# A change to a kernel

A Trainium2 kernel in Tile. Each change is traced through the code before it is run; then its result is given, and at the end why.

## The inputs

From the reference program:

~~~python
D_MODEL = 2048
BATCH = 1
SEQ = 256
DEPTH = 1
MIX_WIDTH = D_MODEL
POOL_WIDTH = MIX_WIDTH // 2
RWKV_WIDTH = MIX_WIDTH - POOL_WIDTH
POOL_WINDOWS = (2, 4, 8, 16)
N_POOL_GROUPS = len(POOL_WINDOWS)
POOL_GROUP = POOL_WIDTH // N_POOL_GROUPS
HEAD_SIZE = 64
N_RWKV_HEADS = RWKV_WIDTH // HEAD_SIZE
D_DECAY_LORA = 64
D_AAA_LORA = 64
D_MV_LORA = 32
D_GATE_LORA = 160
D_FF = 4 * D_MODEL
D_PLE = 256
NORM_EPS = 1e-6
GN_EPS = 64e-5
SHIFT_WIDTH = 3 * RWKV_WIDTH + D_DECAY_LORA + D_AAA_LORA + D_GATE_LORA
IN_WIDTH = POOL_WIDTH + SHIFT_WIDTH
kernel_name = "hymba_pool_rwkv7_hybrid"
_drawn_inputs = setup_inputs
def setup_inputs(seed: int = 0) -> dict:
    key = jax.random.key(seed)
    ks = iter(jax.random.split(key, 40))
    f32 = jnp.float32
    def nrm(shape, scale):
        return jax.random.normal(next(ks), shape, f32) * scale
    def unif(shape, lo, hi):
        return jax.random.uniform(next(ks), shape, f32, minval=lo, maxval=hi)
    L, Lm1, D, R = DEPTH, DEPTH - 1, D_MODEL, RWKV_WIDTH
    return {
        "x": nrm((BATCH, SEQ, D), 1.0),
        "p": nrm((DEPTH, BATCH, SEQ, D_PLE), 1.0),
        "attn_norm": 1.0 + nrm((L, D), 0.02),
        "w_in": nrm((L, D, IN_WIDTH), D ** -0.5),
        "mu_shift": unif((L, SHIFT_WIDTH), 0.0, 1.0),
        "w_vres_dn": nrm((Lm1, D, D_MV_LORA), D ** -0.5),
        "mu_vres": unif((Lm1, D_MV_LORA), 0.0, 1.0),
        "v0": nrm((Lm1, R), 0.5),
        "v_up": nrm((Lm1, D_MV_LORA, R), D_MV_LORA ** -0.5),
        "pool_w": nrm((L, N_POOL_GROUPS, POOL_GROUP, POOL_GROUP), POOL_GROUP ** -0.5),
        "pool_scale": 0.5 + nrm((L, POOL_WIDTH), 0.1),
        "w0": unif((L, R), -4.0, 1.0),
        "w_up": nrm((L, D_DECAY_LORA, R), D_DECAY_LORA ** -0.5),
        "a0": nrm((L, R), 0.3),
        "a_up": nrm((L, D_AAA_LORA, R), D_AAA_LORA ** -0.5),
        "g_up": nrm((L, D_GATE_LORA, R), D_GATE_LORA ** -0.5),
        "k_k": 0.85 + nrm((L, R), 0.05),
        "k_a": 1.0 + nrm((L, R), 0.05),
        "r_k": nrm((L, N_RWKV_HEADS, HEAD_SIZE), 0.1),
        "gn_g": 1.0 + nrm((L, R), 0.02),
        "gn_b": nrm((L, R), 0.02),
        "w_out": nrm((L, MIX_WIDTH, D), MIX_WIDTH ** -0.5),
        "mlp_norm": 1.0 + nrm((L, D), 0.02),
        "w_ffn_up": nrm((L, D, D_FF), D ** -0.5),
        "w_ffn_down": nrm((L, D_FF, D), D_FF ** -0.5),
        "ple_norm": 1.0 + nrm((L, D), 0.02),
        "w_ple_gate": nrm((L, D, D), D ** -0.5),
        "w_ple_proj": nrm((L, D_PLE, D), D_PLE ** -0.5),
        "final_norm": 1.0 + nrm((D,), 0.02),
    }
def setup_inputs(seed=0):
    import zlib
    import numpy as np
    out = dict(_drawn_inputs(seed))
    spreads = {}
    factors = {'attn_norm': 3.654,
     'k_k': 47.686,
     'k_a': 2.773,
     'gn_g': 155.484,
     'gn_b': 165.842,
     'mlp_norm': 10.407,
     'ple_norm': 200.0,
     'final_norm': 20.332,
     'p': 8.0,
     'pool_scale': 6.216,
     'w_ple_gate': 8.0,
     'w_ple_proj': 8.0}
    for name, (base, spread) in spreads.items():
        noise = np.random.default_rng([zlib.crc32(name.encode()), seed]).standard_normal(out[name].shape)
        drawn = base * np.exp(spread * noise) if base else spread * noise
        out[name] = __import__('jax').numpy.asarray(drawn.astype(out[name].dtype))
    for name, factor in factors.items():
        out[name] = (out[name] * factor).astype(out[name].dtype)
    return out
~~~

## The kernel

This version passes the check below. Parts that the changes do not touch are left out, as marked.

~~~python
import math
from contextlib import ExitStack
import concourse.bass as bass
import concourse.tile as tile
from concourse import mybir
from concourse._compat import with_exitstack
from concourse.masks import make_block_diagonal, make_identity, make_upper_triangular
F32 = mybir.dt.float32
F32R = mybir.dt.float32r
AF = mybir.ActivationFunctionType
ALU = mybir.AluOpType
AX = mybir.AxisListType
PSUM = bass.MemoryType.PSUM
T = 256
D = 2048
# ... lines 16 to 24 left out
for _n, _c in (
    ("attn_norm", 16), ("mlp_norm", 16), ("ple_norm", 16),
    ("mu_r", 8), ("mu_k", 8), ("mu_v", 8), ("mu_wag", 3),
# ... lines 28 to 34 left out
def trunk(
# ... lines 36 to 46 left out
    w_out: bass.AP,
# ... lines 48 to 53 left out
):
    nc = tc.nc
    const = ctx.enter_context(tc.tile_pool(name="const", bufs=1))
    wp = ctx.enter_context(tc.tile_pool(name="wp", bufs=3))
# ... lines 58 to 63 left out
    def mm_bank(name):
        if more:
            turns["mm"] += 1
            if turns["mm"] % 4 == 0:
                return more[0].tile([128, 512], F32, tag="mmx", name=name)
        return psm.tile([128, 512], F32, tag="mm", name=name)
# ... lines 70 to 133 left out
        return wp.tile([128, 1024], dt, tag=tag, name=name)
    def load_raw(src, n, name):
        raw = ring("raw", F32, f"raw_{name}")
# ... lines 137 to 139 left out
        wh, wl = ring("wh", F32R, f"wh_{name}"), ring("wl", F32R, f"wl_{name}")
# ... lines 141 to 148 left out
    def prod_cols(banks, tiles, wh, wl, ah, al, first, last, ct0=0):
        for ct, c0 in enumerate(tiles, ct0):
            o = banks[ct // 2][:, (ct % 2) * T : (ct % 2 + 1) * T]
# ... lines 152 to 155 left out
    def prod_toks(banks, wh, wl, ah, al, first, last, tts=(0, 1), n=512):
        for tt in tts:
            a_h, a_l = ah[:, tt * 128 : (tt + 1) * 128], al[:, tt * 128 : (tt + 1) * 128]
            o = banks[tt][:, 0:n]
# ... lines 160 to 162 left out
    def gemm_cols(src, acts, name, consume, hooks=()):
        banks = [mm_bank(f"{name}_b{i}") for i in range(2)]
# ... lines 165 to 167 left out
        for kp in range(nkp):
# ... lines 169 to 171 left out
            for a, (wh, wl) in enumerate(split_w(raw, f"{name}_{kp}")):
                parts.append((kp * 2 + a, wh, wl))
# ... lines 174 to 176 left out
            for group in groups:
                for half in range(2):
                    for k, wh, wl in group:
                        ah, al = acts(k)
                        for ct in (2 * half, 2 * half + 1):
                            prod_cols(banks[half : half + 1], (ct * 128,), wh, wl, ah, al, k == 0, k == 2 * nkp - 1, ct % 2)
                            yield 0.36
            parts = []
        consume(banks)
    def gemm_toks(src, acts, name, consume, kps=None, hooks=(), banks=None, begin=True, end=True):
        banks = [mm_bank(f"{name}_b{i}") for i in range(2)] if banks is None else banks
        kps = list(range(src.shape[0])) if kps is None else kps
        hooks = dict(hooks)
        for i, kp in enumerate(kps):
            if kp in hooks:
                hooks[kp]()
            raw = load_raw(src[kp].rearrange("p a n -> p (a n)"), 1024, f"{name}_{kp}")
            ws = split_w(raw, f"{name}_{kp}")
            order_ = [(a, tt) for a in range(2) for tt in range(2)]
            if i == 0:
                order_.sort(key=lambda at: at[1])
            for a, tt in order_:
                k = kp * 2 + a
                a_ = acts(k)
                ah, al = a_ if isinstance(a_, tuple) else (a_[:, 0, :], a_[:, 1, :])
                prod_toks(banks, *ws[a], ah, al, begin and i + a == 0, end and i == len(kps) - 1 and a == 1, (tt,))
                yield 0.68
        if end:
            consume(banks)
# ... lines 206 to 222 left out
    def fill(us):
        while us > 0 and queue:
            us -= advance()
    def finish(gen):
        while any(g is gen for g in queue):
            advance()
    def queued(gen):
        queue.append(gen)
        return gen
    def run(gen):
        for _ in gen:
            pass
    def a8(slot, name, dt=F32):
        return act.tile([128, 2048], dt, tag=f"a{slot}", name=name)
    def rms_stat(srcs, name):
        s4 = const.tile([128, 2, 2], F32, tag="s4", bufs=2, name=f"s4_{name}")
        for tt in range(2):
# ... lines 240 to 252 left out
    hT_h = [a8(2 + i, f"hTh{i}", F32R) for i in range(2)]
    hT_l = [a8(4 + i, f"hTl{i}", F32R) for i in range(2)]
# ... lines 255 to 257 left out
    rp = rctx.enter_context(tc.tile_pool(name="rp", bufs=1))
    def e4(tag):
        return rp.tile([128, 4, T], F32, tag=tag, name=f"{tag}_t")
# ... lines 261 to 282 left out
    xq = [rp.tile([128, 2, 4, T], F32, tag="AR", bufs=2, name=f"xq{i}") for i in range(2)]
# ... lines 284 to 289 left out
    def squares(q):
        xr_ = xq[q // 2][:, q % 2]
        sq = rp.tile([128, 4, T], F32, tag=f"q{q}", name=f"sqx{q}")
        nc.vector.tensor_tensor(sq, xr_, xr_, op=ALU.mult)
        nc.vector.tensor_tensor(sq[:, 0:2], sq[:, 0:2], sq[:, 2:4], op=ALU.add)
        nc.vector.tensor_tensor(sq[:, 0], sq[:, 0], sq[:, 1], op=ALU.add)
        return sq
    def load_wag(tag, k0, n, eng=nc.sync):
        wr = rp.tile([128, n, 288], F32, tag=tag, name=f"wag{k0}")
# ... lines 299 to 301 left out
        for tt in range(2):
# ... lines 303 to 318 left out
    load_wags(nc.sync, ("zv", 12, 2), ("BK", 14, 2))
    sums = []
    with tc.high_priority(20000):
        for q in range(4):
            sums.append(squares(q))
# ... lines 324 to 327 left out
    for tt in range(2):
# ... lines 329 to 336 left out
    with tc.high_priority(30000):
# ... lines 338 to 341 left out
        dgs = rp.tile([128, 2, 128], F32, tag="gu", name="dgs")
        for tt in range(2):
# ... lines 344 to 349 left out
    def normed(*groups):
        with tc.high_priority(20000):
            xs, hs = [], []
            for k0, n in groups:
                xh = xg[k0 // 4][:, k0 % 4 : k0 % 4 + n]
                nc.vector.tensor_tensor(xh, xh, s_bc.unsqueeze(1).to_broadcast([128, n, T]), op=ALU.mult)
                xs.append(flat(xh))
                hs.append((k0 // 8, slice(k0 % 8 * T, (k0 % 8 + n) * T)))
# ... lines 358 to 366 left out
    def wag_out():
        wagS = rp.tile([128, 576], F32, tag="SC", bufs=2, name="wagS")
        for tt in range(2):
            nc.scalar.activation(wagS[:, tt * 288 : (tt + 1) * 288], wag_banks[tt][:, 0:288], AF.Copy, scale=rs1[:, tt : tt + 1])
        tb, tb2 = rw_bank("wagT"), rw_bank("wagT2")
        for tt in range(2):
# ... lines 373 to 385 left out
    def z_product(i, tag, mu_name, gi, hooks=()):
        box = []
        def consume(banks):
            dst = e4(tag)
            for p in range(4):
                c = PARAM_COLS[mu_name] - m0 + 4 * gi + p
                with tc.high_priority(30000):
                    shift_evac(dst[:, p, :], banks[p // 2][:, p % 2 * T : (p % 2 + 1) * T], col(mu_name, 4 * gi + p), omu[:, c : c + 1])
            box.append(dst)
        return box, queued(gemm_cols(w_in[i + gi], hT, f"{tag}{gi}", consume, hooks))
    def pair_tile(tag, name, **kw):
        t_ = rp.tile([128, 2, 512], F32R, tag=tag, name=name, **kw)
# ... lines 398 to 408 left out
    def head_spread(src, name):
        banks = [rw_bank(f"{name}{p}")[:, 0:T] for p in range(4)]
        for p in range(4):
            r = slice(p * 32, (p + 1) * 32)
            nc.tensor.matmul(banks[p], hsel[r], src[r], start=True, stop=True)
        return banks
# ... lines 415 to 418 left out
    ybuf = a8(1, "ybuf")
# ... lines 420 to 426 left out
    pcs = rp.tile([128, 2, 4, 4], F32, tag="pc", name="pcs")
    def rwkv_lora(gi):
        raw = rp.tile([128, 512], F32, tag="tF", name=f"wa{gi}")
        nc.sync.dma_start(raw, wa_up[:, gi * 512 : (gi + 1) * 512])
        st = {}
        sg, aa = e4("tA"), e4("tD")
        for half in range(2):
            if half:
                fill(0.7)
# ... lines 436 to 452 left out
        st.update(P=P, EI=EI, aa=aa, pc=pc)
        return st
    def rwkv_k(gi, st, zk):
        P, EI, aa = st["P"], st["EI"], st["aa"]
        sq, kkn, k2 = e4("tF"), e4("tB"), e4("tE")
        with tc.high_priority(30000):
            for p in range(4):
                nc.scalar.activation(sq[:, p, :], zk[:, p, :], AF.Square, scale=col("k_k", 4 * gi + p))
        nc.scalar.activation(warm, sq[:, 3, 0:1], AF.Sqrt)
        fill(6.4)
        nb = head_sums(sq, "kkn", 8)
        rn = rp.tile([128, 32], F32, tag="rn", name=f"rn{gi}")
        rnq = rp.tile([128, T], F32, tag="sq", name=f"rnq{gi}")
# ... lines 466 to 472 left out
        fill(4.6)
# ... lines 474 to 484 left out
        AR = rp.tile([128, 4, 4, 2, 64], F32, tag="AR", bufs=2, name=f"AR{gi}")
        BK = rp.tile([128, 4, 4, 2, 64], F32, tag="BK", name=f"BK{gi}")
# ... lines 487 to 492 left out
        nc.vector.tensor_tensor(slot(BK, a_slot[gi]), v3(bb), v3(EI), op=ALU.mult)
        nc.vector.tensor_tensor(slot(BK, r_slot[gi]), v3(k2), v3(EI), op=ALU.mult)
# ... lines 495 to 498 left out
        st.update(k2=k2, AR=AR, BK=BK)
    def rwkv_r(gi, st, zr):
        P, AR, k2 = st["P"], st["AR"], st["k2"]
# ... lines 502 to 512 left out
        st["rk"] = rk
    def rwkv_scores(gi, st, cs=(0, 1, 2, 3)):
        AR, BK = st["AR"], st["BK"]
        if 0 in cs:
            st["SC"] = rp.tile([128, 2, 4, 8, 64], F32, tag="SC", bufs=2, name=f"SC{gi}")
        SC = st["SC"]
        cm = (cmask, cmask1)[gi].rearrange("s (k t) -> s k t", k=2)
        for c in cs:
            if c:
                fill(2.6)
# ... lines 523 to 537 left out
    def rwkv_sources(gi, st):
        BK, pc = st["BK"], st["pc"]
# ... lines 540 to 543 left out
        fill(5.0)
        if gi:
            q2, q3 = (rp.tile([128, n, 4, 128], F32, tag=tg, name=f"BKt1{tg}") for tg, n in (("q2", 2), ("q3", 1)))
            BKt = [q2[:, 0], q2[:, 1], q3[:, 0]]
        else:
            b3 = rp.tile([128, 3, 4, 128], F32, tag="BKt", name="BKt0")
            BKt = [b3[:, c] for c in range(3)]
        for c in range(3):
            b = rw_bank("bkt")
            for p in range(4):
                nc.tensor.transpose(b[:, p * 128 : (p + 1) * 128], BK[:, p, c].rearrange("p i t -> p (i t)"), ident)
            nc.scalar.activation(BKt[c].rearrange("s p j -> s (p j)"), b, AF.Copy)
        st["BKt"] = BKt
    def solved(gi, st):
        return st["SC"][:, a_slot[gi]].rearrange("s c h t -> s (c h) t")
    def inverse(sts):
        AT, X, tmp = (
            rp.tile([128, 32, 32], F32, tag=tg, name=nm) for nm, tg in (("AT", "tB"), ("X", "tD"), ("tmp", "tE"))
        )
        parts = [(solved(gi, st), slice(gi * 64 + q * 32, gi * 64 + q * 32 + 32), slice(q * 32, q * 32 + 32))
                 for gi, st in enumerate(sts) for q in range(2)]
        for a_, r, t_ in parts:
            nc.scalar.activation(tmp[r], a_[r, :, t_], AF.Copy)
        nc.gpsimd.memset(X, 0.0)
        nc.gpsimd.memset(X.rearrange("u j t -> u (j t)")[:, ::33], 1.0)
        yield
        for hf in range(2):
            h = slice(hf * 16, hf * 16 + 16)
            nc.vector.transpose(AT.rearrange("u s t -> u t s")[:, h], tmp.rearrange("s u t -> s t u")[:, h])
            yield
        for k in range(31):
            n, m = k + 1, 31 - k
            t_ = tmp.rearrange("u j t -> u (j t)")[:, 0 : n * m].rearrange("u (j t) -> u j t", t=m)
            nc.vector.tensor_tensor(
                t_, X[:, 0:n, k : k + 1].to_broadcast([128, n, m]),
                AT[:, k, n:32].unsqueeze(1).to_broadcast([128, n, m]), op=ALU.mult,
            )
            nc.vector.tensor_tensor(X[:, 0:n, n:32], X[:, 0:n, n:32], t_, op=ALU.add)
            yield
        T1G = rp.tile([128, 32, 32], F32, tag="tB", name="T1G")
        for hf in range(2):
            h = slice(hf * 16, hf * 16 + 16)
            nc.vector.transpose(T1G.rearrange("t u j -> t j u")[:, h], X[:, h])
            yield
        for hf in range(2):
            h = slice(hf * 16, hf * 16 + 16)
            nc.vector.transpose(tmp.rearrange("j u t -> j t u")[:, h], X.rearrange("u j t -> u t j")[:, h])
            yield
        for a_, r, t_ in parts:
            nc.scalar.activation(a_[r, :, t_], tmp[r], AF.Copy)
        sts[0]["T1G"] = T1G
        yield
    def rwkv_merge(sts):
        T1G = sts[0]["T1G"]
        pairs = [(solved(gi, st), slice(gi * 64, gi * 64 + 32), slice(gi * 64 + 32, gi * 64 + 64)) for gi, st in enumerate(sts)]
        for hf in range(2):
            b = rw_bank("gm")
            for u in range(16):
                uu = hf * 16 + u
                for a_, top, low in pairs:
                    nc.tensor.matmul(b[low, u * 32 : u * 32 + 32], a_[top, uu, 32:64], T1G[top, uu, :], start=True, stop=True)
            for a_, top, low in pairs:
                nc.scalar.activation(T1G[low, hf * 16 : hf * 16 + 16].rearrange("t u j -> t (u j)"), b[low, :], AF.Copy)
        fill(2.6)
        for hf in range(2):
            b = rw_bank("qm")
            for u in range(16):
                uu = hf * 16 + u
                for a_, top, low in pairs:
                    nc.tensor.matmul(b[top, u * 32 : u * 32 + 32], T1G[low, uu, :], a_[low, uu, 32:64], start=True, stop=True)
            for a_, top, low in pairs:
                nc.scalar.activation(
                    a_[top, hf * 16 : hf * 16 + 16, 32:64], b[top, :].rearrange("j (u t) -> j u t", t=32), AF.Copy
                )
    def bonus_sums(gi, st):
        nb = head_sums(st["rk"], "bsum", 1)
        st["bs"] = rp.tile([128, T], F32, tag="sq", name=f"bs{gi}")
        with tc.high_priority(30000):
            nc.scalar.activation(st["bs"], nb, AF.Copy)
    def bonus(st, zv):
        bon = st["rk"]
        for p, b in enumerate(head_spread(st["bs"], "bon")):
            with tc.high_priority(30000):
                nc.vector.tensor_tensor(bon[:, p, :], b, zv[:, p, :], op=ALU.mult)
    def rwkv_values(gi, st, zv):
        bonus(st, zv)
        if gi:
            uv = a8(0, "UV1").rearrange("s (c h i) -> s c h i", c=4, h=8)
            UV = [uv[:, c] for c in range(4)]
        else:
            uvs = [rp.tile([128, 2, 8, 64], F32, tag=f"q{i}", name=f"UV0_{i}") for i in range(2)]
            UV = [uvs[c // 2][:, c % 2] for c in range(4)]
        for tt in range(2):
            b = rw_bank("vt")
            for p in range(4):
                nc.tensor.matmul(b[:, p * 128 : (p + 1) * 128], zv[:, p, tt * 128 : (tt + 1) * 128], cen, start=True, stop=True)
            for i in range(2):
                nc.scalar.activation(flat3(UV[2 * tt + i])[v_rows[gi]], b[i * 64 : (i + 1) * 64, :], AF.Copy)
        st["UV"] = UV
    def rwkv_core(sts):
        Rs = rp.tile([128, 2, 8, 64], F32, tag="tD", name="R")
        yss = [rp.tile([128, 2, 8, 64], F32, tag=tg, name=f"ys{gi}") for gi, tg in enumerate(("tE", "zv"))]
        SCs, UVs, ARs, BKts = ([st[k] for st in sts] for k in ("SC", "UV", "AR", "BKt"))
        def half(b, rows, part):
            return b[rows, part * 256 : part * 256 + 256]
        def direct(bs, c, p):
            for e in range(2):
                for gi in range(2):
                    h = 2 * p + e
                    nc.tensor.matmul(
                        half(bs[e], u_rows[gi], 0)[:, p * 64 : p * 64 + 64],
                        SCs[gi][v_rows[gi], a_slot[gi], c, h, :], UVs[gi][c][v_rows[gi], h, :],
                        start=p == 0, stop=c == 0, skip_group_check=True,
                    )
        def through_state(c, cur, bs, part):
            for p in range(4):
                for gi, e in ((0, 0), (1, 1), (1, 0), (0, 1)):
                    r = slice(e * 64, e * 64 + 64)
                    nc.tensor.matmul(
                        half(bs[e], (u_rows, v_rows)[part][gi], part)[:, p * 64 : p * 64 + 64],
                        ARs[gi][r, p, c, (a_slot, r_slot)[part][gi], :], cur[r, gi, p, :],
                        start=False, stop=False, skip_group_check=True,
                    )
        def by_parity(t_):
            return t_.rearrange("s (p e) i -> s e p i", e=2)
        def quarter(b):
            return b.rearrange("s (p i) -> s p i", i=64)
        bs = [rw_bank(f"dy{e}") for e in range(2)]
        for p in range(4):
            direct(bs, 0, p)
        norms = []
        for c in range(4):
            cur, nxt = states[c % 2], states[(c + 1) % 2]
            if c > 0:
                through_state(c, cur, bs, 0)
            R = Rs[:, c % 2]
            with tc.high_priority(30000):
                for e in range(2):
                    nc.scalar.activation(by_parity(R)[:, e], quarter(half(bs[e], slice(0, 128), 0)), AF.Copy)
                if 0 < c < 3:
# ... lines 684 to 690 stand in the diff
                for gi in range(2):
                    nc.tensor.matmul(
                        us[u_rows[gi], h * 64 : h * 64 + 64], SCs[gi][u_rows[gi], a_slot[gi], c, h, :], R[u_rows[gi], h, :],
                        start=True, stop=True,
                    )
                if c < 3 and h % 2:
                    direct(bn, c + 1, h // 2)
# ... lines 698 to 704 stand in the diff
                        e, p = h % 2, h // 2
                        o = gi * 256 + p * 64
                        nc.tensor.matmul(
                            us[e * 64 : e * 64 + 64, o : o + 64], BKts[gi][c][:, p, e * 64 : e * 64 + 64], UVs[gi][c][:, h, :],
                            start=True, stop=True,
                        )
                add = us.rearrange("j (g p i) -> j g p i", g=2, i=64)
                with tc.high_priority(30000):
                    if c == 0:
                        nc.scalar.activation(nxt, add, AF.Copy)
                    else:
                        nc.vector.tensor_tensor(nxt, nxt, add, op=ALU.add)
            for h in range(8):
                p, e = h // 2, h % 2
                for gi in range(2):
                    nc.tensor.matmul(
                        half(bs[e], v_rows[gi], 1)[:, p * 64 : p * 64 + 64], SCs[gi][:, r_slot[gi], c, h, :], UVs[gi][c][:, h, :],
                        start=False, stop=True, skip_group_check=True,
                    )
            for gi in range(2):
                rows = slice(c % 2 * 64, c % 2 * 64 + 64)
                for e in range(2):
# ... lines 727 to 733 stand in the diff
    def flat3(t_):
        return t_.rearrange("s h i -> s (h i)")
    def group_norm(gi, tt, ysb):
        with tc.high_priority(25000):
            vs = rp.tile([128, 8], F32, tag="gv", bufs=2, name=f"gv{gi}{tt}")
            sq = rp.tile([128, 8, 64], F32, tag="sq", name=f"sqy{gi}{tt}")
            nc.scalar.activation(sq, ysb, AF.Square)
            nc.vector.tensor_reduce(vs, sq, axis=AX.X, op=ALU.add)
            nc.scalar.activation(vs, vs, AF.Sqrt, bias=eps_g, scale=1.0 / 64.0)
            nc.vector.reciprocal(vs, vs)
            nc.vector.tensor_tensor(ysb, ysb, vs.unsqueeze(2).to_broadcast([128, 8, 64]), op=ALU.mult)
        return ysb
    def group_out(gi, tt, ysb, YT):
        b = rw_bank("yt")
        for p in range(4):
            nc.tensor.transpose(b[:, p * 128 : (p + 1) * 128], flat3(ysb)[:, p * 128 : (p + 1) * 128], ident)
        for p in range(4):
            nc.scalar.activation(
                YT[:, p, tt * 128 : (tt + 1) * 128], b[:, p * 128 : (p + 1) * 128], AF.Identity,
                scale=col("gn_g", 4 * gi + p), bias=col("gn_b", 4 * gi + p),
            )
    def gate_load(gi):
        raw = rp.tile([128, 768], F32, tag="gu", name=f"gu{gi}")
        nc.sync.dma_start(raw[:, 0:512], g_up[0:128, gi * 512 : (gi + 1) * 512])
        for half in range(2):
            c0 = gi * 512 + half * 256
            nc.sync.dma_start(raw[half * 32 : half * 32 + 32, 512:768], g_up[128:160, c0 : c0 + 256])
        return raw
    def rwkv_gates(raw):
        banks = [rw_bank("gt") for half in range(2)]
        for p in range(4):
            o = banks[p // 2][:, p % 2 * T : (p % 2 + 1) * T]
            nc.tensor.matmul(o, raw[:, p * 128 : (p + 1) * 128], zg, start=p % 2 == 0, stop=False, skip_group_check=True)
        for j in range(2):
            for half in range(2):
                r = slice(half * 32, half * 32 + 32)
                nc.tensor.matmul(
                    banks[half][:, j * T : (j + 1) * T], raw[r, 512 + j * 128 : 640 + j * 128], zg2[r],
                    start=False, stop=True, skip_group_check=True,
                )
        return banks
    def rwkv_out(YT, bon, banks, mg):
        yf = flat(YT)
        for half in range(2):
            hs = slice(half * 512, (half + 1) * 512)
            nc.vector.tensor_tensor(yf[:, hs], yf[:, hs], flat(bon)[:, hs], op=ALU.add)
            nc.vector.tensor_tensor(yf[:, hs], yf[:, hs], banks[half], op=ALU.mult)
            split_sb(mg[:, hs], mg[:, 1024 + half * 512 : 1536 + half * 512], yf[:, hs])
    def pool_in(i, banks):
        zt = rp.tile([128, 2, 512], F32, tag="zr" if i else "zk", name=f"zt{i}")
        with tc.high_priority(30000):
            for tt in range(2):
                nc.scalar.activation(zt[:, tt], banks[tt], AF.Copy)
        return zt
    def pool_chunk(i, zt):
        ds_ = []
        for wi in range(2):
            g = 2 * i + wi
            bank = rw_bank(f"pd{g}")
            for ct in range(2):
                c = slice(wi * 256 + ct * 128, wi * 256 + ct * 128 + 128)
                nc.tensor.matmul(
                    bank[:, ct * T : ct * T + 144], zt[:, 0, c], wband[:, g, 0:144],
                    start=ct == 0, stop=False, skip_group_check=True,
                )
                nc.tensor.matmul(
                    bank[:, ct * T + 128 : ct * T + T], zt[:, 1, c], wband[:, g, 144:272],
                    start=False, stop=True, skip_group_check=True,
                )
            dh, dl = pair_tile((("tA", "tC"), ("q0", "q1"))[i][wi], f"d{g}")
            split_sb(dh, dl, bank)
            ds_.append([t_.rearrange("p (a t) -> p a t", a=2) for t_ in (dh, dl)])
        return ds_
    def pool_weights(i):
        praw = load_raw(pool_w[i].rearrange("p w k n -> p (w k n)"), 1024, f"pw{i}")
        t_ = rp.tile([128, 2, 2, 512], F32R, tag=("BK", "AR")[i], bufs=1 + i, name=f"pws{i}")
        for wi in range(2):
            split_sb(t_[:, wi, 0], t_[:, wi, 1], praw[:, wi * 512 : (wi + 1) * 512])
        return [(t_[:, wi, 0], t_[:, wi, 1]) for wi in range(2)]
    def pool_mix(i, ds_, pws):
        mp = a8((2, 5)[i], f"mp{i}", F32R)
        with tc.high_priority(30000):
            for wi in range(2):
                wh, wl = pws[wi]
                g = 2 * i + wi
                dh, dl = ds_[wi]
                bank = rw_bank(f"pm{g}")
                for k in range(2):
                    prod_cols([bank], (k * 256, k * 256 + 128), wh, wl, dh[:, k, :], dl[:, k, :], k == 0, k == 1)
                for ct in range(2):
                    j = 2 * wi + ct
                    src = bank[:, ct * T : (ct + 1) * T]
                    h_ap = mp[:, j * T : (j + 1) * T]
                    nc.scalar.activation(h_ap, src, AF.Copy, scale=col("pool_scale", 2 * g + ct))
                    nc.vector.scalar_tensor_tensor(
                        mp[:, 1024 + j * T : 1024 + (j + 1) * T], src, col("pool_scale", 2 * g + ct), h_ap.bitcast(F32),
                        op0=ALU.mult, op1=ALU.subtract,
                    )
# ... lines 832 to 840 stand in the diff
    p_zp1 = queued(gemm_toks(w_in[1], hT, "zp1", lambda banks: pool.append(pool_in(1, banks))))
    def mix(k):
        m, j = mixes[k // 4], k % 4
        return m[:, j * T : (j + 1) * T], m[:, 1024 + j * T : 1024 + (j + 1) * T]
    def residual(banks, n):
        for tt in range(2):
            xs = xr[tt][:, n * 512 : (n + 1) * 512]
            with tc.high_priority(30000):
                nc.vector.tensor_tensor(xs, banks[tt], xs, op=ALU.add)
    fill(3.0)
    wag_out()
    fill(14.0)
    st0 = rwkv_lora(0)
    finish(p_zk0)
    wband = make_bands()
    rwkv_k(0, st0, zk0[0])
    finish(p_zr0)
    rwkv_r(0, st0, zr0[0])
    fill(7.0)
# ... lines 860 to 869 stand in the diff
    rwkv_r(1, st1, zr1[0])
    fill(7.0)
    rwkv_scores(1, st1)
# ... lines 873 to 878 stand in the diff
    fill(4.0)
    rwkv_values(1, st1, zv1[0])
    while beside:
        fill(1.0)
# ... lines 883 to 905 stand in the diff
        if gi == 0:
            gu = gate_load(1)
# ... lines 908 to 916 stand in the diff
    extra.append(fp)
    more.append(ctx.enter_context(tc.tile_pool(name="psx", bufs=1, space=PSUM)))
    psw = ctx.enter_context(tc.tile_pool(name="psw", bufs=2, space=PSUM))
    def wide_bank(name):
        return psw.tile([128, 2, 512], F32, tag="wide", name=name)
    def gemm_wide(src, acts, name, consume):
        for half in range(2):
            bank = wide_bank(f"{name}_w{half}")
            for kq in range(4):
                raw = load_raw(src[half, kq].rearrange("p a n -> p (a n)"), 1024, f"{name}{half}_{kq}")
                for a, (wh, wl) in enumerate(split_w(raw, f"{name}{half}_{kq}")):
                    for b in range(2):
                        k = kq * 4 + 2 * a + b
                        hl = acts(k)
                        for ct in range(2):
                            c = slice(b * 256 + ct * 128, b * 256 + ct * 128 + 128)
                            nc.tensor.matmul(
                                bank[:, ct, :].rearrange("p (s t) -> p s t", s=2), wh[:, c], hl,
                                start=k == 0, stop=False, skip_group_check=True,
                            )
                            nc.tensor.matmul(
                                bank[:, ct, 0:T], wl[:, c], hl[:, 0, :], start=False, stop=k == 15, skip_group_check=True
                            )
            consume(half, bank)
    def transposed(name):
        hl = fp.tile([128, 2, NK, T], F32R, tag="h2", name=name)
        h, l = hl[:, 0], hl[:, 1]
        def part(norm, n):
            for j2 in range(2 * n, 2 * n + 2):
                if j2 % 2 == 0:
                    b = wide_bank(f"{name}t")
                for jj in range(2):
                    j = 2 * j2 + jj
                    for tt in range(2):
                        nc.tensor.transpose(
                            b[:, j2 % 2, jj * T + tt * 128 : jj * T + (tt + 1) * 128], xr[tt][:, j * 128 : (j + 1) * 128], ident
                        )
                for jj in range(2):
                    j = 2 * j2 + jj
                    src = b[:, j2 % 2, jj * T : (jj + 1) * T]
                    nc.scalar.activation(h[:, j, :], src, AF.Copy, scale=col(norm, j))
                    nc.vector.scalar_tensor_tensor(
                        l[:, j, :], src, col(norm, j), h[:, j, :].bitcast(F32), op0=ALU.mult, op1=ALU.subtract
                    )
# ... lines 961 to 971 stand in the diff
        ss2 = rms_stat(xr, "n2")
        nc.vector.tensor_scalar(s2, ss2, 1.0 / D, NORM_EPS, op0=ALU.mult, op1=ALU.add)
        nc.vector.reciprocal(s2, s2)
    kept = []
    keep_at = ["yd"] * 5 + ["a5", "ys", "th"]
    def keep():
        kp = len(kept)
        where = keep_at[kp]
        raw = load_raw(w_gate[3, kp].rearrange("p a n -> p (a n)"), 1024, f"gk{kp}")
        if where == "a5":
            w = a8(5, f"gk{kp}", F32R)
            wh, wl = w[:, 0:1024], w[:, 1024:2048]
        else:
            bufs = {"yd": 10, "ys": 2, "th": 2}[where]
            wh, wl = (fp.tile([128, 1024], F32R, tag=where, bufs=bufs, name=f"gk{kp}{c}") for c in "hl")
        for a in range(2):
            nc.scalar.activation(wh[:, a * 512 : (a + 1) * 512], raw[:, a * 512 : (a + 1) * 512], AF.Copy)
        nc.vector.tensor_tensor(wl, raw, wh.bitcast(F32), op=ALU.subtract)
        kept.append([(wh[:, c : c + 512], wl[:, c : c + 512]) for c in (0, 512)])
    SEVEN = (2, 4, 7, 9, 11, 13)
    F_A11, F_A12, F_A22, F_S1, F_S3, F_S2, F_S4 = range(7)
    def mm(o, l, r, first, last):
        nc.tensor.matmul(o, l, r, start=first, stop=last, skip_group_check=True)
    def mm3(o, a, w, first, last):
        (a_h, a_l), (w_h, w_l) = a, w
        mm(o, a_h, w_h, first, False)
        mm(o, a_h, w_l, False, False)
        mm(o, a_l, w_h, False, last)
    def square_plain(src, pr):
        d = fp.tile([128, 1024], F32R, tag="yd", bufs=10, name=f"yd{pr}")
        split_sb(d[:, 0:512], d[:, 512:1024], src)
        def block(i, j):
            o = j * T + i * 128
            return d[:, o : o + 128], d[:, 512 + o : 512 + o + 128]
        return block
    def square_seven(src, pr, q):
        if q < 4:
            y = a8((0, 1, 2, 5)[q], f"ys{pr}", F32R)[:, 0:1792]
        else:
            y = fp.tile([128, 1792], F32R, tag="ys", bufs=2, name=f"ys{pr}")
        yh, yl = (y[:, c : c + 896].rearrange("p (f t) -> p f t", t=128) for c in (0, 896))
        k1t0, k1t1, k2t0, k2t1 = (src[:, c * 128 : (c + 1) * 128] for c in range(4))
        sf = fp.tile([128, 4, 128], F32, tag="u", bufs=3, name=f"sf{pr}")
        nc.vector.tensor_tensor(sf[:, 0], k1t1, k2t1, op=ALU.add)
        nc.vector.tensor_tensor(sf[:, 1], k1t0, k1t1, op=ALU.subtract)
        nc.vector.tensor_tensor(sf[:, 2], sf[:, 0], k1t0, op=ALU.subtract)
        nc.vector.tensor_tensor(sf[:, 3], k2t0, sf[:, 2], op=ALU.subtract)
        tok0 = src.rearrange("p (k t) -> p k t", k=2)[:, :, 0:128]
        split_sb(yh[:, 0:2], yl[:, 0:2], tok0)
        split_sb(yh[:, 2], yl[:, 2], k2t1)
        split_sb(yh[:, 3:7], yl[:, 3:7], sf)
        return lambda f: (yh[:, f], yl[:, f])
    def weights_seven(ra, rb, name):
        b11, b21, b12, b22 = ra[:, 0:512], ra[:, 512:1024], rb[:, 0:512], rb[:, 512:1024]
        t = [fp.tile([128, 1024], F32, tag="t", bufs=2, name=f"t{i}_{name}") for i in range(2)]
        th = [fp.tile([128, 1024], F32R, tag="th", bufs=2, name=f"th{i}_{name}") for i in range(2)]
        tl = [fp.tile([128, 1024], F32R, tag="tl", bufs=2, name=f"tl{i}_{name}") for i in range(2)]
        ha, hb = (ring("wh", F32R, f"w7h{i}_{name}") for i in range(2))
        la, lb = (ring("wl", F32R, f"w7l{i}_{name}") for i in range(2))
        with tc.high_priority(20000):
            nc.scalar.activation(ha, ra, AF.Copy)
            nc.vector.tensor_tensor(la, ra, ha.bitcast(F32), op=ALU.subtract)
            nc.vector.tensor_tensor(t[0][:, 0:512], b12, b11, op=ALU.subtract)
            nc.vector.tensor_tensor(t[0][:, 512:1024], b22, b12, op=ALU.subtract)
            nc.scalar.activation(hb[:, 512:1024], b22, AF.Copy)
            nc.vector.tensor_tensor(lb[:, 512:1024], b22, hb[:, 512:1024].bitcast(F32), op=ALU.subtract)
            nc.scalar.activation(th[0], t[0], AF.Copy)
            nc.vector.tensor_tensor(t[1][:, 0:512], b22, t[0][:, 0:512], op=ALU.subtract)
            nc.vector.tensor_tensor(t[1][:, 512:1024], b21, t[1][:, 0:512], op=ALU.subtract)
            nc.vector.tensor_tensor(tl[0], t[0], th[0].bitcast(F32), op=ALU.subtract)
            nc.scalar.activation(th[1], t[1], AF.Copy)
            nc.vector.tensor_tensor(tl[1], t[1], th[1].bitcast(F32), op=ALU.subtract)
        def half(h_, l_, c):
# ... lines 1045 to 1050 left out
    def sweep(src, acts, np_, name, residual_, hooks=()):
        hooks = dict(hooks)
        p2, p3, p4, d22 = (mm_bank(f"{name}_{q}") for q in ("p2", "p3", "p4", "d22"))
# ... lines 1054 to 1095 left out
    def scaled_residual(n, tt, src):
        xs = xr[tt][:, n * 512 : (n + 1) * 512]
        with tc.high_priority(30000):
            nc.vector.scalar_tensor_tensor(xs, src, s2[:, tt : tt + 1], xs, op0=ALU.mult, op1=ALU.add)
    def ffn_half(hf):
        acts = []
        for i in range(8):
            f = hf * 8 + i
            def square(bi, bank):
# ... lines 1105 to 1110 left out
                if pr in SEVEN:
                    acts.append(square_seven(r, f"{hf}_{pr}", SEVEN.index(pr)))
                else:
                    acts.append(square_plain(r, f"{hf}_{pr}"))
# ... lines 1115 to 1125 left out
    pp = [a8(1 + tt, f"pp{tt}") for tt in range(2)]
    for n in range(4):
        def copy_out(banks):
            for tt in range(2):
                nc.scalar.activation(pp[tt][:, n * 512 : (n + 1) * 512], banks[tt], AF.Copy)
        run(gemm_toks(w_proj[n], lambda k: (ph[:, k * T : (k + 1) * T], pl[:, k * T : (k + 1) * T]), f"pp{n}", copy_out))
        h3_part("ple_norm", n)
    fn = a8(0, "fn")
    nc.sync.dma_start(fn, fnorm.partition_broadcast(128))
    rs3 = rms_inv(rms_stat(xr, "n3"), "n3")
# ... lines 1136 to 1139 left out
    def gated(tt, n0, n, slot, src, last=False):
# ... lines 1141 to 1147 left out
        nc.vector.tensor_tensor(xr[tt][:, ns], xr[tt][:, ns], pr, op=ALU.add)
        if last:
            nc.vector.tensor_tensor_reduce(
                pr, xr[tt][:, ns], xr[tt][:, ns], 1.0 / D, pre[:, tt : tt + 1], op0=ALU.mult, op1=ALU.add,
# ... lines 1152 to 1154 left out
        nc.scalar.activation(pr, xr[tt][:, ns], AF.Square, scale=D**-0.5, accum_out=ss4[:, tt, slot : slot + 1])
        if n0 + n == (1536, 1792)[tt]:
            nc.vector.tensor_reduce(pre[:, tt : tt + 1], ss4[:, tt], axis=AX.X, op=ALU.add)
        nc.vector.tensor_tensor(xr[tt][:, ns], xr[tt][:, ns], fn[:, ns], op=ALU.mult)
    def gated_both(n):
        return lambda banks: [gated(tt, n * 512, 512, n, banks[tt]) for tt in range(2)]
    for n in range(3):
        run(gemm_toks(w_gate[n], h3, f"gt{n}", gated_both(n), None, {kp: keep for kp in ((1, 3, 5) if n < 2 else (1, 3))}))
    def kept_product(tt, c0, n, name):
        bank = mm_bank(name)
# ... lines 1165 to 1173 left out
    def final(tt, cut):
# ... lines 1175 to 1178 left out
        x_ = xr[tt]
# ... lines 1180 to 1193 left out
def _layout(i):
# ... lines 1195 to 1221 left out
    return {
# ... lines 1223 to 1231 left out
        "w_out": panels(a["w_out"][0]),
# ... lines 1233 to 1238 left out
def kernel(**inputs):
# ... lines 1240 to 1246 left out
    for name, v in _layout(inputs).items():
        v = _np.ascontiguousarray(v)
        arrays[f"in_{name}_dram"] = v
        args.append(nc.dram_tensor(f"in_{name}_dram", v.shape, _mybir.dt.from_np(v.dtype), kind="ExternalInput").ap())
    args.append(nc.dram_tensor("out_0_dram", (T, D), _mybir.dt.float32, kind="ExternalOutput").ap())
# ... lines 1252 to 1255 left out
~~~

## The check

Each version is built for the chip and then run in the instruction-level simulator with its race detector on. The run must end, and the outputs must be finite and agree with the reference within bounds. A version can fail by a data race, a semaphore race, a deadlock, NaN or inf, wrong values, a read of memory that it has not written, or a refusal by the build. The simulator fills memory that was never written with NaN and refuses most reads of bytes that still belong to an earlier tile. Tile gives a tile its slot at its first write; tiles of one tag take their slots in the order in which the code first writes them, while other ready work may be reordered; a deadlock over slots is found when the kernel is built.

## Change 1, to the kernel above

~~~diff
--- before.py
+++ after.py
@@ -684,7 +684,7 @@
                     nc.vector.tensor_tensor(nxt, cur, pcs[:, :, :, c : c + 1].to_broadcast([128, 2, 4, 64]), op=ALU.mult)
             if c > 0:
                 through_state(c, cur, bs, 1)
-            fill(1.5)
+            fill(2.4)
             us = rw_bank("us")
             bn = [rw_bank(f"dy{e}") for e in range(2)] if c < 3 else None
             for h in range(8):
@@ -698,7 +698,7 @@
             with tc.high_priority(30000):
                 nc.scalar.activation(flat3(UVs[0][c])[LO], us[LO, :], AF.Copy)
                 nc.vector.tensor_copy(flat3(UVs[1][c])[HI], us[HI, :])
-            fill(1.5)
+            fill(2.4)
             if c < 3:
                 for gi in range(2):
                     for h in range(8):
@@ -727,7 +727,7 @@
                     nc.scalar.activation(by_parity(yss[gi][rows, c // 2])[:, e], quarter(half(bs[e], v_rows[gi], 1)), AF.Copy)
             bs = bn
             if c < 3:
-                fill(1.8)
+                fill(2.4)
             if c % 2:
                 norms.append([group_norm(gi, c // 2, yss[gi][:, c // 2]) for gi in range(2)])
         return norms
@@ -832,9 +832,9 @@
         return mp
     zk0, p_zk0 = z_product(4, "zk", "mu_k", 0)
     zr0, p_zr0 = z_product(2, "zr", "mu_r", 0)
-    zv0, p_zv0 = z_product(6, "zv", "mu_v", 0)
     zk1, p_zk1 = z_product(4, "zk", "mu_k", 1)
     zr1, p_zr1 = z_product(2, "zr", "mu_r", 1)
+    zv0, p_zv0 = z_product(6, "zv", "mu_v", 0)
     zv1, p_zv1 = z_product(6, "zv", "mu_v", 1)
     pool, mixes, xr = [], [], []
     p_zp0 = queued(gemm_toks(w_in[0], hT, "zp0", lambda banks: pool.append(pool_in(0, banks))))
@@ -860,10 +860,7 @@
     rwkv_scores(0, st0)
     rwkv_sources(0, st0)
     bonus_sums(0, st0)
-    finish(p_zv0)
-    fill(4.0)
     st1 = rwkv_lora(1)
-    rwkv_values(0, st0, zv0[0])
     finish(p_zk1)
     rwkv_k(1, st1, zk1[0])
     finish(p_zr1)
@@ -873,6 +870,9 @@
     sts = (st0, st1)
     beside += [inverse(sts), 1.0, 0.0]
     rwkv_sources(1, st1)
+    finish(p_zv0)
+    fill(4.0)
+    rwkv_values(0, st0, zv0[0])
     bonus_sums(1, st1)
     finish(p_zv1)
     gu = gate_load(0)
@@ -883,23 +883,14 @@
     rwkv_merge(sts)
     fill(3.0)
     norms = rwkv_core(sts)
-    finish(p_zp1)
-    xr.extend(a8(3 + tt, f"x{tt}") for tt in range(2))
-    for tt in range(2):
-        nc.sync.dma_start(xr[tt], x[tt * 128 : (tt + 1) * 128, :])
     YTs = [yb(gi, 1) for gi in range(2)]
-    pws = [pool_weights(i) for i in range(2)]
+    pws = [pool_weights(0)]
     ds0 = pool_chunk(0, pool[0])
     for gi in range(2):
         group_out(gi, 0, norms[0][gi], YTs[gi])
-    ds1 = pool_chunk(1, pool[1])
-    mixes.append(pool_mix(0, ds0, pws[0]))
-    o0 = [mm_bank(f"o0_b{i}") for i in range(2)]
-    p_o0 = [queued(gemm_toks(w_out[0], mix, "o0", None, kps, (), o0, kps[0] == 0, False)) for kps in ((0, 1), (2, 3))]
-    fill(1.4)
+    fill(4.0)
     for gi in range(2):
         group_out(gi, 1, norms[1][gi], YTs[gi])
-    mixes.append(pool_mix(1, ds1, pws[1]))
     mgs = []
     for gi in range(2):
         banks = rwkv_gates(gu)
@@ -908,9 +899,21 @@
         mgs.append(a8(gi, f"mg{gi}", F32R))
         rwkv_out(YTs[gi], sts[gi]["rk"], banks, mgs[gi])
         fill(3.0)
-    finish(p_o0[0])
-    finish(p_o0[1])
-    mixes += mgs
+    finish(p_zp1)
+    xr.extend(a8(3 + tt, f"x{tt}") for tt in range(2))
+    for tt in range(2):
+        nc.sync.dma_start(xr[tt], x[tt * 128 : (tt + 1) * 128, :])
+    mixes += [pool_mix(0, ds0, pws[0]), None] + mgs
+    o0 = [mm_bank(f"o0_b{i}") for i in range(2)]
+    def out0(*kps):
+        return gemm_toks(w_out[0], mix, "o0", lambda banks: residual(banks, 0), kps, (), o0, 4 in kps, 2 in kps)
+    run(out0(4, 5))
+    pws.append(pool_weights(1))
+    ds1 = pool_chunk(1, pool[1])
+    run(out0(6, 7))
+    mixes[1] = pool_mix(1, ds1, pws[1])
+    run(out0(0, 1))
+    run(out0(2, 3))
     order.close()
     rctx.close()
     fp = ctx.enter_context(tc.tile_pool(name="fp", bufs=1))
@@ -961,11 +964,8 @@
         return part, lambda k: hl[:, :, k, :]
     h2_part, h2 = transposed("h2")
     for n in range(4):
-        done = lambda banks: residual(banks, n)
-        if n == 0:
-            run(gemm_toks(w_out[n], mix, f"o{n}", done, (4, 5, 6, 7), (), o0, False))
-        else:
-            run(gemm_toks(w_out[n], mix, f"o{n}", done))
+        if n:
+            run(gemm_toks(w_out[n], mix, f"o{n}", lambda banks: residual(banks, n)))
         h2_part("mlp_norm", n)
     s2 = const.tile([128, 2], F32, name="s2sq")
     def inv_ms():
~~~

### Trace

1. The hunks in order:
 - Hunk 1: `fill(1.5)` becomes `fill(2.4)` before the `us` bank of `rwkv_core`.
 - Hunk 2: the same ahead of the state update.
 - Hunk 3: `fill(1.8)` becomes `fill(2.4)` at the chunk end.
 - Hunk 4: `z_product(6, "zv", "mu_v", 0)` is queued behind zk1 and zr1 instead of ahead of them; tag `zv`.
 - Hunk 5: `finish(p_zv0)`, `fill(4.0)` and `rwkv_values(0, ...)` leave the place around `rwkv_lora(1)`.
 - Hunk 6: they return after `rwkv_sources(1, st1)`. Tags in play: `zv`, `sq`, `q0`, `q1`, the rw banks.
 - Hunk 7: the pool mixing, the `xr` loads and `finish(p_zp1)` move later; `pool_weights(1)` is split off; a8 slots 2 to 5, tags `BK`, `AR`, `tA`, `tC`, `q0`, `q1`.
 - Hunk 8: `p_o0` goes; `out0` runs panels 4,5, 6,7, 0,1, 2,3 into the two `o0` banks.
 - Hunk 9: n = 0 of the w_out loop no longer runs a product.

2. Hunks 1 to 3. `fill` only advances generators in `queue`. During the core the queue holds what is left of zp0 and zp1. Their consumers call `pool_in`, which first writes `zk` or `zr` tiles; zk1 and zr1 were read in `rwkv_k(1)` and `rwkv_r(1)`, earlier in the code. `zt` for zp0 therefore waits only on finished readers. Nothing stands against the longer fills.

3. Hunk 4, tag `zk`. Does zk1's tile get written before zk0's reads are issued? One product takes 16 k values times 4 column tiles at 0.36, about 23. After `finish(p_zk0)`, `rwkv_k(0)` spends 6.4 + 4.6 = 11 on zr0, and `finish(p_zr0)` drains the rest. So zk1's consume comes after `rwkv_k(0)`. zr1 follows `rwkv_r(0)` in the same way. zv0 now comes after zr1; its tag `zv` was last held by `load_wags(... ("zv", 12, 2) ...)`, whose use lies before `wag_out`. zv1 is written only after the queue has passed zv0: `finish(p_zv0)`, `fill(4.0)`, then `rwkv_values(0)` reads zv0, and 4.0 is less than 23. So `zv` stays in order.

4. Hunks 5 and 6: what does `rwkv_values(0)` read that was written long before? `bonus(st, zv)` runs `head_spread(st["bs"], "bon")`, and `bs` is made in `bonus_sums(0, st0)`:
 `st["bs"] = rp.tile([128, T], F32, tag="sq", name=f"bs{gi}")`.
 Pool `rp` has `bufs=1` and this call names no other count, so tag `sq` has one slot. Other users of `sq`: `rnq = rp.tile([128, T], F32, tag="sq", name=f"rnq{gi}")` in `rwkv_k`, and `sqy` in `group_norm`.

5. The order of `sq` before the change: rnq0, bs0 written in `bonus_sums(0)`, bs0 read in `rwkv_values(0)`, then rnq1 in `rwkv_k(1)`, bs1. After it: rnq0, bs0 written, `rwkv_lora(1)`, `rwkv_k(1)` writing rnq1, `rwkv_r(1)`, `rwkv_scores(1)`, `rwkv_sources(1)`, and only then the read of bs0. So rnq1's first write must have the slot while bs0 still has readers to come: the four matmuls of `head_spread`, `nc.tensor.matmul(banks[p], hsel[r], src[r], ...)`.

6. Can those four matmuls be pulled ahead of rnq1? Their inputs, `hsel` and bs0, are ready early, and they do not need zv0. But each writes a fresh bank from `rw_bank(f"{name}{p}")`. The definition of `rw_bank` is left out; the calls give only a name, so its tiles share a tag or a few. Tiles of one tag are first written in code order. The rw banks in front of `bon` include the `bkt` banks of `rwkv_sources(1)`:
 `b = rw_bank("bkt")` with `nc.tensor.transpose(b[...], BK[:, p, c]..., ident)`.
 Those need BK1. BK1 is written in `rwkv_k(1)` by `nc.vector.tensor_tensor(slot(BK, a_slot[gi]), v3(bb), v3(EI), op=ALU.mult)` and its `k2` twin.

7. Does BK1 depend on rnq1? The making of `bb` falls in lines 487 to 492, which are left out, as is the filling of rnq. What is printed: `nb = head_sums(sq, "kkn", 8)` sums the squares of the scaled k, `rn` and `rnq` follow at once, and `kkn` is the normalised key, with `bb` multiplied after it. rnq is `[128, T]`, the shape which `head_spread` takes as `src[r]`, so rnq1 also most likely goes through `head_spread` into rw banks that precede `bon`. Either way rnq1 is consumed inside `rwkv_k(1)`, on the path to BK1 or to an rw bank.

8. The loop, link by link:
 - rnq1's first write waits for bs0's release.
 - bs0's release waits for the `bon` matmuls.
 - The `bon` matmuls wait for their rw slots, behind the `bkt` banks.
 - Those wait for BK1, which waits for rnq1.
 No fill breaks it, since no generator reads bs0. That is a slot deadlock, found when the kernel is built.

9. Remaining places, briefly. UV0 goes to `q0`, `q1`, while BKt1 uses `q2`, `q3`: disjoint. `inverse` takes `tB`, `tD`, `tE`, none of them touched by `rwkv_values(0)`. `st0["rk"]` lives until `rwkv_out` in either order; its tag is in left-out lines.

10. Hunk 7: `xr` takes slots 3 and 4 and `pool_mix` slots 2 and 5, all holding hT; `finish(p_zp1)` puts the last hT reader in front of them. `pool_chunk(1, pool[1])` comes after `finish(p_zp1)`, so `pool[1]` exists. `pool_weights(1)` uses `AR` with `bufs=1 + i` = 2; AR1 was last read in the core. ds1 in `q0`, `q1` follows UV0's last read in the core.

11. Hunk 8: k = 8 to 11 reads `mixes[2]`, 12 to 15 `mixes[3]`, 0 to 3 `mixes[0]`, 4 to 7 `mixes[1]`, set before `run(out0(2, 3))`. `begin` is true only for (4, 5), so start falls on its first product for each tt; `end` is true only for (2, 3), which calls `residual`. `xr` has been loaded by then. Every panel is summed once. Hunk 9 leaves `h2_part` for n = 0 after that residual. These hunks hold.

12. Weighing: the single fault is the one-slot tag `sq`, with bs0 still to be read when rnq1 must be written and the reading matmuls behind banks that need rnq1. It does not depend on timing, and it comes before any run. The unseen lines of `rw_bank` and of `bb` leave a little doubt. The forecast is a deadlock at build.

Verdict before the run: it deadlocks (chance of passing: 5 in 100).

### Result

The version deadlocked.

~~~text
DeadlockException: Deadlock detected!
Tile gu1_3421 (needed by I-3422, InstDMACopy from kernel.py::757) is waiting for a slot of tag 'gu' of pool 'rp' (bufs=1); all of that tag's slots are held by gu0_2433.
Tile x1_3454 (needed by I-3456, InstDMACopy from kernel.py::905) is waiting for a slot of tag 'a4' of pool 'act' (bufs=1); all of that tag's slots are held by hTl0_157.
Tile x0_3453 (needed by I-3455, InstDMACopy from kernel.py::905) is waiting for a slot of tag 'a3' of pool 'act' (bufs=1); all of that tag's slots are held by hTh1_156.
Tile X_1981 (needed by I-1987, InstMemset from kernel.py::567) is waiting for a slot of tag 'tD' of pool 'rp' (bufs=1); all of that tag's slots are held by tD_t_1339.
Tile rnq1_1516 (needed by I-1520, InstTensorTensor from kernel.py::470) is waiting for a slot of tag 'sq' of pool 'rp' (bufs=1); all of that tag's slots are held by bs0_1334.
Tile wh_zr1_6_1659 (needed by I-1661, InstActivation from kernel.py::143) is waiting for a slot of tag 'wh' of pool 'wp' (bufs=3); all of that tag's slots are held by wh_zr1_3_1541, wh_zr1_4_1597, wh_zr1_5_1628.
Tile tmp_1982 (needed by I-1983, InstActivation from kernel.py::566) is waiting for a slot of tag 'tE' of pool 'rp' (bufs=1); all of that tag's slots are held by tE_t_1399.
Tile raw_zv0_1_1743 (needed by I-1744, InstDMACopy from kernel.py::137) is waiting for a slot of tag 'raw' of pool 'wp' (bufs=3); all of that tag's slots are held by raw_zr1_6_1657, raw_zr1_7_1688, raw_zv0_0_1736.
If the tiles on a line above must be live at the same time, raise bufs= for their tag or give some of them another tag.
  line 1252, in kernel: with _tile.TileContext(nc) as tc:
~~~

## Trying a fix

Steps 4, 5 and 8 found it: `rnq1_1516` waits at line 470 for `sq`, `bufs=1`, held by `bs0_1334`. A repair must write bs0 after rnq1's reads; moving `bonus_sums(0, st0)` down does so without another slot, because `bonus` keeps rk0 alive anyway.

~~~diff
--- before.py
+++ after.py
@@ -860,5 +860,4 @@
     rwkv_scores(0, st0)
     rwkv_sources(0, st0)
-    bonus_sums(0, st0)
     st1 = rwkv_lora(1)
     finish(p_zk1)
@@ -871,4 +870,5 @@
     beside += [inverse(sts), 1.0, 0.0]
     rwkv_sources(1, st1)
+    bonus_sums(0, st0)
     finish(p_zv0)
     fill(4.0)
~~~

Tag `sq` is now first written as rnq0, rnq1, bs0, bs1, and bs0's readers in `rwkv_values(0)` precede `bonus_sums(1)`. No tile or byte of SBUF is added, and rk0 lives no longer than before. The risk is a second fault that the deadlock hid, most likely in the reordered pool mixing and `out0`, whose neighbouring lines are partly left out; their printed tags and flags look sound. Chance of passing: 82 in 100.

The patched version passed the check.

The run confirms that first writing bs0 behind rnq1 clears the deadlock, and no hidden second fault shows; the patched version was not run on a chip. The patch cures the fault and gives up the early place of `bonus_sums(0, st0)`, with its possible overlap with the second group's key work. "A repair must write bs0 after rnq1's reads" is too strong: a separate slot for bs0 could also break the cycle.

## Why change 1 failed

The rule comes from the check's text: tiles of one tag are first written in code order. With one slot, every reader of the earlier tile must therefore be able to run before the next tile's first write. That a reader has its inputs early is not enough when its output bank stands behind work that needs the later tile. In the original kernel `rwkv_values(0, st0, zv0[0])` stood ahead of `rwkv_k(1, ...)` and kept this order.

On a chip. The build stops while the instructions are being ordered, so no program exists and nothing reaches a chip.

The trace in hindsight. Steps 5 and 8 decided it and hold on the tag order and the resulting stop. Steps 6 and 7 rest partly on left-out lines: the tags behind `rw_bank`, and the path from rnq1 to `bb`. Step 7 also counts among what is printed that `kkn` is the normalised key and that `bb` is multiplied after it; no printed line shows either. The sentence of step 2 that `fill` only advances generators in `queue` is too narrow: `while beside: fill(1.0)` can end only if `fill` also steps what `beside` holds. That loop stands before the core, so the finding of step 2 is not changed. The runs settle that removing the overlap of bs0 and rnq1 is enough, not which of those paths closed the cycle. The patched version keeps the moved `rwkv_values(0, ...)`, the longer fills and the `out0` order, and its pass agrees with the clearances in steps 2, 3 and 9 to 11.

To carry over. When a call that reads a tile is moved later past another block, list every tile that it reads and that was written before that block, and check whether the block's own tiles of the same tag need that tile's slot back. If one does, the moved reader must be able to run before that tile's first write, its output bank included.
